# A change to a kernel

A Trainium2 kernel in raw Bass. Each change is traced through the code before it is run; then its result is given, and at the end why.

## The inputs

From the reference program:

~~~python
D_MODEL = 1024
BATCH = 1
SEQ = 128
DEPTH = 2
DEC_BATCH = 1
DEC_SEQ = 256
PAST_LEN = 128
GRID_W = 64
N_EVEN = (DEPTH + 1) // 2
N_ODD = DEPTH // 2
D_A = D_MODEL // 2
D_B = D_MODEL - D_A
A_HEADS = 4
A_DK = D_A // A_HEADS
A_DV = D_A // A_HEADS
B_HEADS = 8
B_DH = D_B // B_HEADS
NA_ROWS = 8
NA_COLS = 16
CHUNK = 32
Q_BLOCK = 128
CONV_W = 3
D_FF = ((8 * D_MODEL // 3 + 127) // 128) * 128
N_MOD = 9
AB_IN = 5 * D_A + 3 * D_B
EPS = 1e-6
LB_MAX = 1.0 - 1e-4
kernel_name = "hybrid_hgrn2_natten_shortconv_diffusion_step"
_drawn_inputs = setup_inputs
def setup_inputs(seed: int = 0) -> dict:
    key = jax.random.key(seed)
    ks = jax.random.split(key, 24)
    D = D_MODEL
    def nrm(k, shape, s):
        return jax.random.normal(k, shape, jnp.float32) * s
    return {
        'x_prompt': nrm(ks[0], (BATCH, SEQ, D), 1.0),
        'x_sample': nrm(ks[1], (DEC_BATCH, DEC_SEQ, D), 1.0),
        'c': nrm(ks[2], (DEC_BATCH, D), 1.0),
        'state_hgrn': nrm(ks[3], (DEC_BATCH, N_EVEN, 2, A_HEADS, A_DK, A_DV), 0.5),
        'cache_k': nrm(ks[4], (DEC_BATCH, N_EVEN, B_HEADS, PAST_LEN, B_DH), 1.0),
        'cache_v': nrm(ks[5], (DEC_BATCH, N_EVEN, B_HEADS, PAST_LEN, B_DH), 1.0),
        'c_ctx': nrm(ks[6], (D,), 1.0),
        'mod_w': nrm(ks[7], (DEPTH, D, N_MOD * D), D ** -0.5),
        'mod_b': nrm(ks[8], (DEPTH, N_MOD * D), 0.02),
        'norm_pre': 1.0 + nrm(ks[9], (DEPTH, 3, D), 0.02),
        'norm_post': 1.0 + nrm(ks[10], (DEPTH, 3, D), 0.02),
        'ffn_w_in': nrm(ks[11], (DEPTH, 2, D, 2 * D_FF), D ** -0.5),
        'ffn_w_out': nrm(ks[12], (DEPTH, 2, D_FF, D), D_FF ** -0.5),
        'ab_w_in': nrm(ks[13], (N_EVEN, D, AB_IN), D ** -0.5),
        'ab_w_out': nrm(ks[14], (N_EVEN, D_A + D_B, D), (D_A + D_B) ** -0.5),
        'a_lb': nrm(ks[15], (N_EVEN, 2, D_A), 1.0),
        'a_gnorm': 1.0 + nrm(ks[16], (N_EVEN, A_DV), 0.02),
        'b_rpb': nrm(ks[17], (N_EVEN, B_HEADS, 2 * NA_ROWS - 1, 2 * NA_COLS - 1), 0.1),
        'cv_w_in': nrm(ks[18], (N_ODD, D, 3 * D), D ** -0.5),
        'cv_conv': nrm(ks[19], (N_ODD, CONV_W, D), CONV_W ** -0.5),
        'cv_w_out': nrm(ks[20], (N_ODD, D, D), D ** -0.5),
    }
def setup_inputs(seed=0):
    import zlib
    import numpy as np
    out = dict(_drawn_inputs(seed))
    spreads = {}
    factors = {'norm_post': 2.95, 'a_gnorm': 4.979, 'b_rpb': 5.025}
    for name, (base, spread) in spreads.items():
        noise = np.random.default_rng([zlib.crc32(name.encode()), seed]).standard_normal(out[name].shape)
        drawn = base * np.exp(spread * noise) if base else spread * noise
        out[name] = __import__('jax').numpy.asarray(drawn.astype(out[name].dtype))
    for name, factor in factors.items():
        out[name] = (out[name] * factor).astype(out[name].dtype)
    return out
~~~

## The kernel

This version passes the check below. Parts that the changes do not touch are left out, as marked.

~~~python
from contextlib import ExitStack
import numpy as np
import concourse.bass as bass
from concourse import mybir
P = 128
D_MODEL, SEQ, DEC_SEQ, DEPTH = 1024, 128, 256, 2
NT = SEQ + DEC_SEQ
GROUPS = ((0, SEQ), (SEQ, NT))
KD = D_MODEL // P
D_FF = 2816
KF = D_FF // P
D_A = D_MODEL // 2
HEADS_A, HEADS_B, DH = 4, 8, 64
AB_IN = 8 * D_A
GRID_W, NA_COLS, NA_ROWS, ROWS = 64, 16, 8, DEC_SEQ // 64
RPB_W, RPB_H = 2 * NA_COLS - 1, 2 * NA_ROWS - 1
TOKS = NT // P
UNITS = HEADS_A * TOKS
EPS = 1e-6
LB_MAX = 1.0 - 1e-4
LEVELS = 7
PADDED = NT + 3
RING = 6
NEG = -1e30
# ... lines 25 to 27 left out
ALU = mybir.AluOpType
ACT = mybir.ActivationFunctionType
AX = mybir.AxisListType
PAR_MOD, PAR_PRE, PAR_POST, PAR_CONV, PAR_LB, PAR_GN, PAR_COND = 0, 144, 192, 240, 264, 272, 273
PAR_ROWS = 289
SUBLAYERS = (("ffn", 0), ("even", 0), ("ffn", 1), ("ffn", 2), ("odd", 0), ("ffn", 3))
HALF = (0.5, 1.0, 0.5, 0.5, 1.0, 0.5)
BETWEEN = ("modB", "modD", "modE", "modH", "modJ")
MOD_GROUPS = {"mod0": 2, "modA": 1, "modK": 1, "modL": 1, "modB": 1, "modC": 6, "modD": 1, "modE": 1, "modG": 1,
              "modH": 1, "modI": 1, "modJ": 1}
def first_group(st):
    names = list(MOD_GROUPS)
    return sum(MOD_GROUPS[n] for n in names[:names.index(st)])
MOD_BANK = [7, 6, 7, 3, 2, 6, 3, 3, 3, 3, 3, 3, 6, 6, 7, 6, 0, 6]
IN_SLOTS = {"ffn": 22, "even": 16, "odd": 12}
OUT_SLOTS = {"ffn": 12, "even": 4, "odd": 4}
def between(s):
    return first_group(BETWEEN[s - 1])
def constants():
    s = np.arange(P)[:, None]
    t = np.arange(P)[None, :]
    masks = np.zeros((P, LEVELS, P), np.int32)
    for lv in range(LEVELS):
        b = 1 << lv
        masks[:, lv] = (s // (2 * b) == t // (2 * b)) & (s // b != t // b)
# ... lines 53 to 59 left out
    def run(st, a, b):
        return [(st, n) for n in range(a, b)]
# ... lines 62 to 92 left out
def trunk(nc, x_prompt, x_sample, c, state_hgrn, cache_k, cache_v, c_ctx, mod_w, mod_b, norm_pre, norm_post,
# ... lines 94 to 98 left out
    with ctx:
        def sb(name, shape, dt=F32):
            return ctx.enter_context(nc.sbuf_tensor(name, shape, dt))
        def sem(name):
            return ctx.enter_context(nc.semaphore(name))
        X = sb("X", [P, KD, NT])
        RAW = sb("RAW", [P, RING, 8, 256])
        WH = sb("WH", [P, 4, 8, P], F32R)
        WL = sb("WL", [P, 4, 8, P], F32R)
        TT = sb("TT", [P, 4, NT])
        SQ = sb("SQ", [P, 2, NT])
        with nc.sbuf_tensor("BELOW_KPL", [P, 512], F32):
            with nc.sbuf_tensor("KPL", [P, 4, P], F32R) as KPL:
                pass
        SUMS = sb("SUMS", [P, 3 * NT])
        ACC, ROOT, RSTD = (SUMS[:, i * NT:(i + 1) * NT] for i in range(3))
        IDENT = sb("IDENT", [P, P])
        ONES = sb("ONES", [P, P])
        LMASK = sb("LMASK", [P, LEVELS, P], I32)
        WINDOW = sb("WINDOW", [P, GRID_W])
        PAR = sb("PAR", [P, NT])
        COND = sb("COND", [P, KD, 32])
        ROWS = sb("ROWS", [P, 256])
        MOD = sb("MOD", [P, 144, 2])
        CA = sb("CA", [P, 6, KD, 2])
        CC = sb("CC", [P, 6, KD, 2])
        LBT = sb("LBT", [P, 4, 8])
        SMALL = sb("SMALL", [P, 3, 4])
        STAT = sb("STAT", [P, 8, TOKS])
        W7 = sb("W7", [P, 2, 2])
        EPSC = sb("EPSC", [P, 1])
        with nc.sbuf_tensor("OUTF", [P, KD, NT], F32) as OUTF:
            pass
        HH = sb("HH", [P, KD, NT], F32R)
        HL = sb("HL", [P, KD, NT], F32R)
        MIX_WORDS = 17152
        with nc.sbuf_tensor("AH", [P, KF, NT], F32R) as AH:
            with nc.sbuf_tensor("AL", [P, KF, NT], F32R) as AL:
                pass
        with ExitStack() as over_mix:
            def under(name, *shape):
                return over_mix.enter_context(nc.sbuf_tensor(name, [P, *shape], F32R))
            BQH, BKH = under("BQH", 4, NT), under("BKH", 4, NT)
            under("BELOW_KPH", 4 * NT + 384)
            KPH = under("KPH", 4, P)
            under("BELOW_BQL", 512 + 5 * 4 * NT)
            BQL, BKL = under("BQL", 4, NT), under("BKL", 4, NT)
        MIX = sb("MIX", [P, MIX_WORDS])
        def mix(at, *shape):
            n = int(np.prod(shape))
            v = MIX[:, at:at + n]
            if len(shape) == 2:
                return v.rearrange("p (a b) -> p a b", a=shape[0])
            if len(shape) == 3:
                return v.rearrange("p (a b c) -> p a b c", a=shape[0], b=shape[1])
            return v
        W15 = 4 * NT
        AT0_BIAS = 10 * W15 + 1408
        BQ, BK, BV = mix(0, 4, NT), mix(W15, 4, NT), mix(2 * W15, TOKS, 512)
        BIAS = [mix(3 * W15, 6, GRID_W), mix(AT0_BIAS, 6, GRID_W)]
        CV = mix(3 * W15 + 896, HEADS_B, DH)
        KP = SUMS[:, 0:512].rearrange("p (a b) -> p a b", a=4)
        AT0 = 3 * W15 + 1408
        QF, KFW, FF, FB, KBW, V, G = (mix(AT0 + i * W15, 4, NT) for i in range(7))
        VT = mix(AT0 + 5 * W15, TOKS, 512)
        CKR = TT[:, :, :].rearrange("p a b -> p (a b)")[:, 0:512]
        QB = BK
        ATT = mix(2 * W15, UNITS, P)
        ST = mix(3 * W15 + 384, 8, P)
        OUTM = mix(AT0 + 2 * W15, KD, NT)
        KS = G.rearrange("p h n -> p (h n)").rearrange("p (u t) -> p u t", u=UNITS)
        KJ = TT[:, :, :].rearrange("p a b -> p (a b)")
        KTOK = TT[:, :, :].rearrange("p a b -> p (a b)")[:, 0:1024].rearrange("p (h j t) -> p h j t", h=2, j=4)
        KOUT = SQ[:, :, :].rearrange("p a b -> p (a b)")[:, 0:512]
        CB, CG = mix(0, KD, PADDED), mix(KD * PADDED, KD, PADDED)
        U = mix(2 * KD * PADDED, 2, PADDED)
        Y = mix((2 * KD + 2) * PADDED, PADDED)
        OUTC = mix((2 * KD + 3) * PADDED + 1, KD, NT)
        XS = mix(0, TOKS, D_MODEL)
        XSQ = mix(TOKS * D_MODEL, TOKS, D_MODEL)
        PS = TT[:, 0:1, :].rearrange("p a (t n) -> p (a t) n", t=3)
        bank = [ctx.enter_context(nc.psum_tensor(f"bank{i}", [P, 512], F32)) for i in range(8)]
# ... lines 181 to 231 left out
        cat_hi, cat_ready = sem("cat_hi"), sem("cat_ready")
        sig_done, prep, ks_done, qb_done, q_gated, k_joined = (
            sem(n) for n in ("sig_done", "prep", "ks_done", "qb_done", "q_gated", "k_joined"))
        diag_mm, diag_out = sem("diag_mm"), sem("diag_out")
        lvl_mm, lvl_out, lvl_q, lvl_k, lvl_t = (sem(n) for n in ("lvl_mm", "lvl_out", "lvl_q", "lvl_k", "lvl_t"))
        state_landed, state_stored = sem("state_landed"), sem("state_stored")
        k_turned, k_copied, st_mm, st_ready = sem("k_turned"), sem("k_copied"), sem("st_mm"), sem("st_ready")
# ... lines 239 to 242 left out
        def ring_at(st, j):
            return place[st, j] % RING, place[st, j] // RING
        def src_of(st, n):
            def cols(w, col, k0=0, k1=8):
                return w.rearrange("(k p) n -> p k n", p=P)[:, k0:k1, bass.ds(col, 256)]
# ... lines 248 to 262 left out
        AB_ORDER = [10, 11, 12, 13, 14, 15, 2, 3, 4, 5, 0, 1, 6, 7, 8, 9]
        def used(st, n, b):
            return 4 + 2 * (stages[st]["m"] + n) + b + 1
# ... lines 266 to 270 left out
                def half(b=b):
                    if b == 0:
                        e.wait_ge(raw_landed[p], (i + uses + 1) * 16)
                    e.wait_ge(half_used, i * 12 + (2 * m + b + 1))
                    e.activation(WH[:, (2 * m + b) % 4, 0:nk, :], RAW[:, p, 0:nk, b * P:(b + 1) * P],
                                 ACT.Copy).then_inc(half_hi, 1)
                yield_b.append(half)
            return yield_b
        def split_dve(e, st, jj, nk, i=0):
            out = []
            p, _ = ring_at(st, jj)
            m = stages[st]["m"] + jj
            for b in range(2):
                def half(b=b):
                    k = (2 * m + b) % 4
                    e.wait_ge(half_hi, i * 12 + (2 * m + b + 1))
                    e.tensor_tensor(WL[:, k, 0:nk, :], RAW[:, p, 0:nk, b * P:(b + 1) * P],
                                    WH[:, k, 0:nk, :].bitcast(F32), ALU.subtract).then_inc(half_ready, 1)
                out.append(half)
            return out
        def out_nk(st, n):
            kind = SUBLAYERS[int(st[-1])][0]
            return min(8, KF - 8 * (n % 3)) if kind == "ffn" and st.startswith("out") else 8
        def ahead(e, split, s, part, n):
            st, n2 = f"{part}{s}", n + 2
            if n2 >= stages[st]["n"]:
                if part == "out" and s == 5 or part == "in" and SUBLAYERS[s][0] == "even":
                    return [lambda: None] * 2
                st, n2 = f"in{s + 1}" if part == "out" else f"out{s}", n2 - stages[st]["n"]
            return split(e, st, n2, out_nk(st, n2))
        def ffn_pairs(e, body, after_first):
            body(0, 0)
            after_first()
            with e.Fori(0, 3) as i:
                for j in (2, 4, 6):
                    body(i, j)
            body(0, 20)
        def pe_half(e, st, jj, xh, xl, nk, out, first, last, i=0):
            H = 2 * stages[st]["m"] + jj
            e.wait_ge(half_ready, i * 12 + (H + 1))
            k = H % 4
            for kk in range(nk):
                e.matmul(out, WH[:, k, kk, :], xh(kk), start=(first and kk == 0), stop=False)
                e.matmul(out, WH[:, k, kk, :], xl(kk), start=False, stop=False)
                mm = e.matmul(out, WL[:, k, kk, :], xh(kk), start=False, stop=(last and kk == nk - 1))
            mm.then_inc(half_used, 1)
        def pe_four(e, st, outs, order, high_ready, ready, tail):
            H = 2 * stages[st]["m"]
# ... lines 319 to 345 left out
        def cols3(t):
            return t[:, 0:NT]
        hh = lambda kk: HH[:, kk, :]
        hl = lambda kk: HL[:, kk, :]
        def ab_bank(tau):
            return bank[tau % 4 if tau < 12 else tau % 3 if tau < 24 else 4 + tau % 4]
        def two_halves(t, other, at, blocks, b, left=0, right=None):
            a, z = t.rearrange("p h n -> p (h n)"), other.rearrange("p h n -> p (h n)")
            step = z.offset - a.offset + (b if right is None else right) - left
            return bass.AP(tensor=a.tensor, offset=a.offset + at + left, ap=[a.ap[0], [2 * b, blocks], [step, 2], [1, b]])
        def two_totals(t, other, at, blocks, b, left, right, n):
            a, z = t.rearrange("p h n -> p (h n)"), other.rearrange("p h n -> p (h n)")
            step = z.offset - a.offset + right - left
            return bass.AP(tensor=a.tensor, offset=a.offset + at + left, ap=[a.ap[0], [2 * b, blocks], [step, 2], [0, n]])
        def mirrored(t):
            rows = t[:, SEQ:NT].rearrange("p (r c) -> p r c", c=GRID_W)
            return rows[:, :, ::-1]
        def in_rows(t):
            return t[:, SEQ:NT].rearrange("p (r c) -> p r c", c=GRID_W)
# ... lines 365 to 367 left out
            def load(st, jj, src, nk, i=0):
                p, _ = ring_at(st, jj)
                return sp.dma_start(RAW[:, p, 0:nk, :], src).then_inc(raw_landed[p], 16)
            def wait_ring(g):
                if g >= RING:
                    kind, count = freed[g - RING]
                    if kind == "split":
                        sp.wait_ge(half_ready, 2 * count)
                    else:
                        sp.wait_ge(mod_used, count)
# ... lines 378 to 391 left out
        def _(pool):
            pool.memset(ONES[:], 1.0)
            pool.memset(COND[:], 0.0)
            pool.memset(W7[:], 1.0)
            pool.memset(EPSC[:], EPS).then_inc(const_set, 1)
            def first_splits(st):
                pool.wait_ge(half_ready, 2 * stages[st]["m"])
                for n in range(2):
                    for half in split_dve(pool, st, n, 8):
                        half()
            def half_low(st):
                pool.wait_ge(half_ready, 2 * stages[st]["m"] + 3)
                split_dve(pool, st, 1, 8)[1]()
            first_splits("in0")
            pool.dma_start(LMASK[:], level_masks).then_inc(masks_landed, 16)
            pool.dma_start(WINDOW[:], window_mask).then_inc(masks_landed, 16)
            half_low("in1")
            pool.wait_ge(masks_landed, 16 * 2)
            pool.wait_ge(h_ready, 16)
            pool.dma_start(CKR, cache_k[0, 0].rearrange("h t d -> t h d")).then_inc(ctx_landed, 16)
            pool.dma_start(CV, cache_v[0, 0].rearrange("h t d -> t h d")).then_inc(ctx_landed, 16)
            def bias_load(h):
                for j in range(2):
                    off = h * RPB_H * RPB_W + (5 - j) * RPB_W + NA_COLS - 1 - (GRID_W - 1)
                    pool.dma_start(BIAS[h % 2][64 * j:64 * j + 64], bass.AP(
                        tensor=b_rpb.tensor, offset=b_rpb.offset + off,
                        ap=[[1, GRID_W], [RPB_W, 6], [1, GRID_W]])).then_inc(bias_landed[h % 2], 16)
            bias_load(0)
            bias_load(1)
            for h in range(HEADS_B):
                pool.wait_ge(bias_landed[h % 2], 32 * (h // 2 + 1))
                pool.tensor_tensor(BIAS[h % 2], BIAS[h % 2], WINDOW[:].rearrange("p (a b) -> p a b", a=1)
                                   .broadcast_to([P, 6, GRID_W]), ALU.add).then_inc(bias_ready, 1)
                if 1 <= h < HEADS_B - 1:
                    pool.wait_ge(s_biased, 2 * h)
                    bias_load(h + 1)
            pool.wait_ge(pv_done, 24)
            pool.dma_start(ST, state_hgrn[0, 0].rearrange("w h k v -> k (w h) v")).then_inc(state_landed, 16)
            pool.wait_ge(lvl_q, 3 * LEVELS)
            first_splits("out1")
            for s in range(2, 6):
                half_low(f"in{s}")
        @block.scalar
        def _(act):
            act.dma_start(IDENT[:], identity).then_inc(setup_landed, 16)
            rows = [(PAR_MOD, mod_b.rearrange("l (t p) -> (l t) p", p=P)),
                    (PAR_PRE, norm_pre.rearrange("l j (t p) -> (l j t) p", p=P)),
                    (PAR_POST, norm_post.rearrange("l j (t p) -> (l j t) p", p=P)),
                    (PAR_CONV, cv_conv.rearrange("o w (t p) -> (o w t) p", p=P)),
                    (PAR_LB, a_lb.rearrange("o w (t p) -> (o w t) p", p=P)),
                    (PAR_GN, a_gnorm),
                    (PAR_COND, c_ctx.rearrange("(t p) -> t p", p=P)),
                    (PAR_COND + 8, c[0].rearrange("(t p) -> t p", p=P))]
            n_par = 0
            for r0, src in rows:
                done, n = 0, src.shape[0]
                while done < n:
                    tile, at = divmod(r0 + done, P)
                    k = min(n - done, P - at)
                    act.dma_start(PS[at:at + k, tile, :], src[done:done + k, :]).then_inc(setup_landed, 16)
                    done += k
                    n_par += 1
            assert n_par == 10, n_par
            xr = [x_prompt[0], x_sample[0, 0:P], x_sample[0, P:2 * P]]
            for t in range(TOKS):
                act.dma_start(XS[:, t, :], xr[t]).then_inc(x_landed, 16)
            act.wait_ge(par_ready, 1)
            act.wait_ge(const_set, 1)
            act.activation(COND[:, :, 0:2], PAR[:, PAR_COND:PAR_COND + 16].rearrange("p (g k) -> p k g", g=2),
                           ACT.Silu).then_inc(cond_ready, 1)
            act.wait_ge(lb_step, 1)
            act.activation(LBT[:, 0, :], LBT[:, 1, :], ACT.Exp).then_inc(lb_step, 1)
            def mod_rows_out(g):
                B = bank[MOD_BANK[g]]
                act.wait_ge(mod_used, 4 * g + 4)
                if g >= 1:
                    act.wait_ge(mod_turned, g)
                act.activation(ROWS[:], B[:, 0:256], ACT.Copy).then_inc(mod_rows, 1)
            def mod_cols_out(g):
                B = bank[MOD_BANK[g]]
                act.wait_ge(mod_turned, g + 1)
                act.activation(MOD[:, 8 * g:8 * g + 8, :].rearrange("p t g -> p (t g)"), B[:, 0:16],
                               ACT.Copy).then_inc(mod_cols, 1)
            def root(src, at, when):
                act.wait_ge(*when)
                act.activation(STAT[:, at, :], src, ACT.Sqrt, bias=EPSC[:, 0:1],
                               scale=1.0 / D_MODEL).then_inc(root_done, 1)
# ... lines 479 to 494 left out
            def tile_squares(s, st, n, b, d):
                act.wait_ge(half_used, used(st, n, b))
                B = bank[4 + d % 4]
# ... lines 498 to 510 left out
            def tile_scaled(s, OUT, d):
                for g, (t0, t1) in enumerate(GROUPS):
                    a = act.activation(OUT[:, d, t0:t1], bank[4 + d % 4][:, t0:t1], ACT.Copy,
                                       scale=CC[:, s, d, g:g + 1])
                a.then_inc(out_done, 1)
            def out_tile(s, OUT, st, n, b, d):
                tile_squares(s, st, n, b, d)
                tile_scaled(s, OUT, d)
# ... lines 519 to 568 left out
            def even(s):
                def proj(tau):
                    part, q = divmod(AB_ORDER[tau // 2] * 2 + tau % 2, 4)
                    if tau < 28:
                        halves_ahead = ahead(act, split_act, s, "in", tau // 2)
                    else:
                        halves_ahead = split_act(act, f"out{s}", tau // 2 - 14, 8)
                    if part in (3, 7):
                        if tau % 2 == 0:
                            return
                        dst = (VT if part == 3 else BV)[:, :, (q // 2) * 256:(q // 2) * 256 + 256]
                        act.wait_ge(half_used, used(f"in{s}", tau // 2, 1))
                        act.activation(dst[:, 0:2, :], ab_bank(tau - 1)[:].rearrange("p (t n) -> p t n", t=2),
                                       ACT.Copy).then_inc(proj_out, 1)
                        act.activation(dst[:, 2, :], ab_bank(tau)[:, 0:256], ACT.Copy).then_inc(proj_out, 1)
                        halves_ahead[0]()
                        halves_ahead[1]()
                        return
                    B = ab_bank(tau)
                    if part == 4:
                        act.wait_ge(half_used, used(f"in{s}", tau // 2, tau % 2))
                        act.wait_ge(diag_mm, 3)
                        act.activation(G[:, q, :], cols3(B), ACT.Silu).then_inc(proj_out, 1)
                        halves_ahead[tau % 2]()
                        return
                    halves_ahead[tau % 2]()
                    act.wait_ge(half_used, used(f"in{s}", tau // 2, tau % 2))
                    if part == 5:
                        act.activation(BQH[:, q, 0:SEQ], B[:, 0:SEQ], ACT.Copy)
                        act.activation(in_rows(BQH[:, q, :]), mirrored(B), ACT.Copy).then_inc(proj_out, 1)
                        return
                    if part == 6:
                        act.activation(KP[:, q, :], B[:, 0:SEQ], ACT.Copy)
                        act.activation(KPH[:, q, :], B[:, 0:SEQ], ACT.Copy)
                        act.activation(BKH[:, q, 0:DEC_SEQ], B[:, SEQ:NT], ACT.Copy).then_inc(proj_out, 1)
                        return
                    act.activation({0: QF, 1: FF, 2: FB}[part][:, q, :], cols3(B), ACT.Copy).then_inc(proj_out, 1)
                def gate_sigmoids(w):
                    z, k = (FF, FB)[w], (KFW, KBW)[w]
                    act.wait_ge(proj_out, 16 + 4 * w)
                    act.activation(k, z, ACT.Sigmoid, scale=-1.0).then_inc(sig_done, 1)
                    act.wait_ge(sig_done, 2 * w + 1)
                    act.activation(z, z, ACT.Sigmoid).then_inc(sig_done, 1)
# ... lines 612 to 627 left out
                              BV[:, 0, :].rearrange("p (h d) -> p h d", h=HEADS_B)).then_inc(v_stored, 16)
                g0 = first_group("modC")
                for step in range(24 + 3):
                    u = step
                    if u < 24:
                        act.wait_ge(s_max, 2 * u + 2)
                        if u >= 4:
                            act.wait_ge(p_turned, u - 3)
                        n = P if u % 3 == 0 else NT
                        act.activation(TT[:, u % 4, 0:n], bank[4 + u % 2][:, 0:n], ACT.Exp,
                                       bias=SMALL[:, 0, u % 4:u % 4 + 1], scale=DH ** -0.5,
                                       accum_out=SMALL[:, 1, u % 4:u % 4 + 1]).then_inc(s_exp, 1)
                    if step % 4 == 1 and step > 1:
                        mod_cols_out(g0 + step // 4 - 1)
                    u = step - 2
                    if 0 <= u < 24:
                        n = P if u % 3 == 0 else NT
                        act.wait_ge(p_turned, u + 1)
                        if u == 0:
                            act.wait_ge(k_stored, 16)
                        if u >= 2:
                            act.wait_ge(pv_done, u - 1)
                        act.activation(SQ[:, u % 2, 0:n], bank[6][:, 0:n], ACT.Copy).then_inc(p_copied, 1)
                    u = step - 3
                    if 0 <= u < 24 and u % 6 == 5:
                        act.wait_ge(pv_done, u + 1)
                        act.activation(BQ[:, u // 6, 0:SEQ], bank[7][:, 0:SEQ], ACT.Copy)
                        act.activation(in_rows(BQ[:, u // 6, :]), mirrored(bank[7]), ACT.Copy).then_inc(ob_done, 1)
                    if step % 4 == 0 and step > 0:
                        mod_rows_out(g0 + step // 4 - 1)
                    if step < 24 and step % 2 == 0:
                        proj(12 + step // 2)
                    if step in (7, 15):
                        gate_sigmoids(step // 8)
                def join(lv):
                    b = 1 << lv
                    for j in range(3):
                        if lv:
                            act.wait_ge(lvl_k, 3 * (lv - 1) + j + 1)
                        act.activation(KJ[:, 512 * j:512 * j + 512].rearrange("p (m w i) -> p m w i", w=2, i=b),
                                       two_halves(KFW, KBW, 512 * j, 256 // b, b), ACT.Copy).then_inc(k_joined, 1)
                act.wait_ge(prep, 18)
                for lv in range(LEVELS):
                    join(lv)
                    proj(24 + lv)
                proj(31)
                for ht in range(4):
                    act.activation(HH[:, 4 + ht, :], BQ[:, ht, :], ACT.Copy).then_inc(cat_hi, 1)
                for h in range(HEADS_A):
                    act.wait_ge(k_turned, h + 1)
                    if h >= 2:
                        act.wait_ge(st_mm, h - 1)
                    act.activation(KTOK[:, h % 2].rearrange("p j t -> p (j t)"), bank[5][:],
                                   ACT.Copy).then_inc(k_copied, 1)
                def head_root(h):
                    act.wait_ge(o_stat, h + 1)
                    if h >= 1:
                        act.wait_ge(o_step, 3 * (h - 1) + 1)
                    act.activation(ROOT[:], cols3(bank[h]), ACT.Sqrt, bias=EPSC[:, 0:1],
                                   scale=1.0 / P).then_inc(o_root, 1)
                for h in range(HEADS_A):
                    act.wait_ge(st_ready, 4 * h + 4)
                    if h == 0:
                        act.wait_ge(st_ready, 4 * HEADS_A)
                        for w in range(2):
                            act.dma_start(state_new[0, 0, w].rearrange("h k v -> k h v"),
                                          (KFW, KBW)[w][:, :, 0:P]).then_inc(state_stored, 16)
                    act.wait_ge(o_mm, h + 1)
                    if h >= 2:
                        act.wait_ge(o_stat, h - 1)
                    act.activation(SQ[:, h % 2, :], cols3(bank[h]), ACT.Square).then_inc(o_sq, 1)
                    act.activation(FF[:, h, :], cols3(bank[h]), ACT.Copy).then_inc(o_copied, 1)
                    if h == 1:
                        head_root(0)
                for h in range(1, HEADS_A + 1):
                    if h < HEADS_A:
                        head_root(h)
                    if h >= 1:
                        act.wait_ge(o_step, 3 * h)
                        act.activation(HH[:, h - 1, :], FF[:, h - 1, :], ACT.Copy).then_inc(cat_hi, 1)
                act.wait_ge(state_stored, 32)
                for n in range(3):
# ... lines 710 to 769 left out
        def _(dve):
# ... lines 771 to 807 left out
            def one_over(at, n):
                dve.wait_ge(root_done, n)
                dve.reciprocal(STAT[:, at + 1, :], STAT[:, at, :]).then_inc(rstd_done, 1)
            def scaled(s, d):
                if d >= 2:
                    dve.wait_ge(h_hi, 8 * s + d - 1)
                    dve.wait_ge(h_full, 8 * s + d - 1)
                dve.tensor_tensor(TT[:, d % 2, :], X[:, d, :], cols3(bank[5]), ALU.mult).then_inc(h_scaled, 1)
            def full(s, d):
                dve.wait_ge(h_scaled, 8 * s + d + 1)
                if d >= 2:
                    dve.wait_ge(h_ready, 8 * s + d - 1)
                for g, (t0, t1) in enumerate(GROUPS):
                    x = dve.tensor_scalar(TT[:, 2 + d % 2, t0:t1], TT[:, d % 2, t0:t1], CA[:, s, d, g:g + 1],
                                          MOD[:, 24 * s + d, g:g + 1], ALU.mult, ALU.add)
                x.then_inc(h_full, 1)
            def low(s, d):
                dve.wait_ge(h_full, 8 * s + d + 1)
                dve.wait_ge(h_hi, 8 * s + d + 1)
                dve.tensor_tensor(HL[:, d, :], TT[:, 2 + d % 2, :], HH[:, d, :].bitcast(F32),
                                  ALU.subtract).then_inc(h_ready, 1)
# ... lines 829 to 850 left out
            def scale_y(s, OUT, d):
                dve.wait_ge(row_bcast, 2 * s + 2)
                dve.wait_ge(out_done, 4 + 8 * s + d + 1)
                dve.tensor_tensor(OUT[:, d, :], OUT[:, d, :], cols3(bank[4]), ALU.mult).then_inc(y_scaled, 1)
            def add_y(OUT, d, n):
                dve.wait_ge(y_scaled, n)
                dve.tensor_tensor(X[:, d, :], X[:, d, :], OUT[:, d, :], ALU.add).then_inc(x_new, 1)
# ... lines 858 to 935 left out
            def even(s):
                def proj(tau):
                    halves_ahead = ahead(dve, split_dve, s, "in", tau // 2)
                    if AB_ORDER[tau // 2] // 2 not in (3, 7):
                        halves_ahead[tau % 2]()
                    elif tau % 2:
                        halves_ahead[0]()
                        halves_ahead[1]()
                def proj_low(tau):
                    part, q = divmod(AB_ORDER[tau // 2] * 2 + tau % 2, 4)
                    B = bank[tau % 4]
                    dve.wait_ge(proj_out, tau + 1)
                    if part == 5:
                        dve.tensor_tensor(BQL[:, q, 0:SEQ], B[:, 0:SEQ], BQH[:, q, 0:SEQ].bitcast(F32), ALU.subtract)
                        dve.tensor_tensor(in_rows(BQL[:, q, :]), mirrored(B), in_rows(BQH[:, q, :].bitcast(F32)),
                                          ALU.subtract).then_inc(proj_lo, 1)
                    else:
                        dve.tensor_tensor(KPL[:, q, :], B[:, 0:SEQ], KPH[:, q, :].bitcast(F32), ALU.subtract)
                        dve.tensor_tensor(BKL[:, q, 0:DEC_SEQ], B[:, SEQ:NT], BKH[:, q, 0:DEC_SEQ].bitcast(F32),
                                          ALU.subtract).then_inc(proj_lo, 1)
                ticks = [0]
                def tick(x):
                    x.then_inc(prep, 1)
                    ticks[0] += 1
                def gate(t, w, k=False):
                    for h in range(HEADS_A):
                        lb, one_less = LBT[:, 2, 4 * w + h:4 * w + h + 1], LBT[:, 3, 4 * w + h:4 * w + h + 1]
                        if k:
                            tick(dve.tensor_scalar(t[:, h, :], t[:, h, :], one_less, None, ALU.mult))
                        else:
                            tick(dve.tensor_scalar(t[:, h, :], t[:, h, :], one_less, lb, ALU.mult, ALU.add))
                def clamp(t):
                    dve.wait_ge(prep, ticks[0])
                    tick(dve.tensor_scalar(t, t, 1e-30, None, ALU.max))
# ... lines 970 to 980 left out
                for step in range(24 + 1):
# ... lines 982 to 1007 left out
                    if step in (9, 17):
                        w = step // 8 - 1
                        dve.wait_ge(sig_done, 2 * w + 2)
                        gate((FF, FB)[w], w)
                    if step in (10, 18):
                        gate((KFW, KBW)[step // 8 - 1], step // 8 - 1, k=True)
                    if step in (11, 19):
                        clamp((FF, FB)[step // 8 - 1])
                    if step % 4 == 2 and 6 <= step < 26:
                        coefficients(g0 + step // 4 - 1)
# ... lines 1018 to 1021 left out
                for j in range(3):
                    dve.tensor_tensor(flat(G, j), flat(KFW, j), flat(KBW, j), ALU.add).then_inc(ks_done, 1)
                dve.wait_ge(proj_out, 24)
                for j in range(3):
                    dve.tensor_tensor(flat(QB, j), flat(QF, j), flat(FB, j), ALU.mult).then_inc(qb_done, 1)
                dve.wait_ge(pv_done, 24)
                dve.wait_ge(v_stored, 16)
                for j in range(3):
                    dve.wait_ge(diag_mm, j + 1)
                    dve.tensor_copy(ATT[:, 4 * j:4 * j + 4, :].rearrange("p u t -> p (u t)"),
                                    bank[j][:]).then_inc(diag_out, 1)
                    dve.wait_ge(qb_done, j + 1)
                    dve.tensor_tensor(flat(QF, j), flat(QF, j), flat(FF, j), ALU.mult).then_inc(q_gated, 1)
                coefficients(g0 + 5)
                def cat_lo(ht):
                    dve.wait_ge(cat_hi, ht + 1)
                    dve.tensor_tensor(HL[:, 4 + ht, :], BQ[:, ht, :], HH[:, 4 + ht, :].bitcast(F32),
                                      ALU.subtract).then_inc(cat_ready, 1)
                def totals(lv, j):
                    b = 1 << lv
                    dve.wait_ge(lvl_k, 3 * lv + j + 1)
                    dve.wait_ge(lvl_q, 3 * lv + j + 1)
                    left, right = (two_totals(FF, FB, 512 * j, 256 // b, b, at, at, 1) for at in (0, b))
                    dve.tensor_tensor(left, left, right, ALU.mult).then_inc(lvl_t, 1)
                for lv in range(LEVELS):
                    b = 1 << lv
                    for j in range(3):
                        dve.wait_ge(lvl_mm, 3 * lv + j + 1)
                        if lv == 0:
                            dve.wait_ge(diag_out, j + 1)
                        else:
                            dve.wait_ge(lvl_out, 3 * (lv - 1) + j + 1)
                            dve.wait_ge(lvl_t, 3 * (lv - 1) + j + 1)
                        mask = LMASK[:, lv:lv + 1, :].broadcast_to([P, 4, P])
                        dve.copy_predicated(ATT[:, 4 * j:4 * j + 4, :], mask,
                                            bank[j][:].rearrange("p (u t) -> p u t", u=4)).then_inc(lvl_out, 1)
                        if lv == 0:
                            dve.wait_ge(q_gated, j + 1)
                        k = two_halves(KFW, KBW, 512 * j, 256 // b, b)
                        dve.tensor_tensor(k, k, two_totals(FF, FB, 512 * j, 256 // b, b, b, 0, b),
                                          ALU.mult).then_inc(lvl_k, 1)
                        q = two_halves(QB, QF, 512 * j, 256 // b, b)
                        dve.tensor_tensor(q, q, two_totals(FB, FF, 512 * j, 256 // b, b, b, 0, b),
                                          ALU.mult).then_inc(lvl_q, 1)
                        if j:
                            totals(lv, j - 1)
                    if 1 <= lv <= 4:
                        split_dve(dve, f"in{s}", 14 + (lv - 1) // 2, 8)[(lv - 1) % 2]()
                    totals(lv, 2)
                for ht in range(4):
                    cat_lo(ht)
                dve.wait_ge(state_landed, 16)
                dve.wait_ge(lvl_t, 3 * LEVELS)
                for h in range(HEADS_A):
                    dve.wait_ge(st_mm, h + 1)
                    B = bank[3 + h % 2]
                    for w in range(2):
                        k, f = (KFW, KBW)[w], (FF, FB)[w]
                        unit = 1 + w
                        dve.tensor_copy(k[:, h, 0:P], B[:, 256 * w:256 * w + P]).then_inc(st_ready, 1)
                        dve.scalar_tensor_tensor(k[:, h, P:2 * P], ST[:, 4 * w + h, :], f[:, h, unit * P:unit * P + 1],
                                                 B[:, 256 * w + P:256 * w + 256], ALU.mult, ALU.add) \
                            .then_inc(st_ready, 1)
                def head_lo(h):
                    dve.wait_ge(cat_hi, 4 + h + 1)
                    dve.tensor_tensor(HL[:, h, :], FF[:, h, :], HH[:, h, :].bitcast(F32),
                                      ALU.subtract).then_inc(cat_ready, 1)
                dve.wait_ge(proj_out, 32)
                for h in range(HEADS_A):
                    dve.wait_ge(o_root, h + 1)
                    dve.reciprocal(RSTD[:], ROOT[:]).then_inc(o_step, 1)
                    if h:
                        head_lo(h - 1)
                    dve.wait_ge(o_step, 3 * h + 1)
                    dve.tensor_tensor(FF[:, h, :], FF[:, h, :], RSTD[:], ALU.mult).then_inc(o_step, 1)
                    dve.wait_ge(o_step, 3 * h + 2)
                    dve.scalar_tensor_tensor(FF[:, h, :], FF[:, h, :], PAR[:, PAR_GN:PAR_GN + 1], G[:, h, :],
                                             ALU.mult, ALU.mult).then_inc(o_step, 1)
                head_lo(HEADS_A - 1)
# ... lines 1101 to 1112 left out
                def conv_lo(d):
                    dve.wait_ge(cat_hi, 8 + d + 1)
                    dve.wait_ge(conv_done, d + 1)
                    for g, (t0, t1) in enumerate(GROUPS):
                        x = dve.tensor_tensor(HL[:, d, t0:t1], CG[:, d, t0 + 1 + g:t1 + 1 + g],
                                              HH[:, d, t0:t1].bitcast(F32), ALU.subtract)
                    x.then_inc(cat_ready, 1)
# ... lines 1120 to 1187 left out
        def _(pe):
# ... lines 1189 to 1213 left out
            def mod_turn(g):
                pick = IDENT[:].rearrange("p (q r) -> p q r", r=32)[:, :, 0:2]
                B = bank[MOD_BANK[g]]
                pe.wait_ge(mod_rows, g + 1)
                for h in range(2):
                    mm = pe.matmul(B[:, 8 * h:8 * h + 8].rearrange("p (q g) -> p q g", g=2),
                                   ROWS[:, h * P:(h + 1) * P], pick, start=True, stop=True)
                mm.then_inc(mod_turned, 1)
            def mod_group(st):
                mod_pair(st, 0)
                mod_pair(st, 2)
            def sums(B, src, weights, columns, opens=False, closes=False):
                for t in range(TOKS):
                    mm = pe.matmul(B[:, columns(t)], src[:, t * P:(t + 1) * P], weights(t),
                                   start=opens and t == 0, stop=closes and t == TOKS - 1)
                return mm
            def spread(B, at):
                for t in range(TOKS):
                    mm = pe.matmul(B[:, t * P:(t + 1) * P], STAT[:, at, t:t + 1].broadcast_to([P, P]), IDENT[:],
                                   start=True, stop=True)
                mm.then_inc(row_bcast, 1)
            def first_four(s):
                steps = pe_four(pe, f"in{s}", [cols3(bank[b]) for b in range(4)], range(KD),
                                lambda kk: pe.wait_ge(h_hi, 8 * s + kk + 1),
                                lambda kk: pe.wait_ge(h_ready, 8 * s + kk + 1), 2)
                next(steps)
                if s:
                    mod_pair(BETWEEN[s - 1], 2, range(2 if SUBLAYERS[s - 1][0] == "ffn" else 5, KD))
                for _ in steps:
                    pass
# ... lines 1244 to 1296 left out
                def quarter_pair(i, jj):
                    for j in jj:
                        r = j % 3
                        for b in range(2):
                            t = (2 * (j // 3) + b) % 4
                            if r == 0:
                                pe.wait_ge(out_done, i * 4 + (8 * s + 2 * (j // 3) + b + 1))
                            if b == 0:
                                pe.wait_ge(act_ready, 2 + 22 * f + min(8 * r + 8, KF))
                            pe_half(pe, st, 2 * j + b, lambda kk: AH[:, 8 * r + kk, :],
                                    lambda kk: AL[:, 8 * r + kk, :], out_nk(st, j), cols3(bank[4 + t]),
                                    r == 0, r == 2, i)
# ... lines 1309 to 1322 left out
            def out_four(s, order, ready):
                pe.wait_ge(out_done, 8 * s + 4)
                return pe_four(pe, f"out{s}", [cols3(bank[4 + b]) for b in range(4)], order, ready, ready, 1)
            def out_small(s):
                for n in range(2, 4):
                    for b in range(2):
                        d = 2 * n + b
                        pe.wait_ge(out_done, 8 * s + d + 1)
                        pe_half(pe, f"out{s}", d, hh, hl, 8, cols3(bank[4 + d % 4]), True, True)
            def even(s):
                def proj(tau):
                    if tau in (24, 25):
                        pe.wait_ge(s_exp, tau - 1)
                    elif tau == 26:
                        pe.wait_ge(p_copied, 24)
                    elif tau == 27:
                        pe.wait_ge(ob_done, 4)
                    else:
                        pe.wait_ge(proj_out, tau - 2 if tau in range(15, 24) else tau - 3)
                    if tau in range(4, 12):
                        pe.wait_ge(proj_lo, tau - 3)
                    part = AB_ORDER[tau // 2] // 2
                    if part not in (3, 7):
                        pe_half(pe, f"in{s}", tau, hh, hl, 8, cols3(ab_bank(tau)), True, True)
                        return
                    j = tau // 2
                    H = 2 * (stages[f"in{s}"]["m"] + j)
                    k = H % 4
                    pe.wait_ge(half_ready, H + 2)
                    for t in ((0, 1), (2,))[tau % 2]:
                        out = ab_bank(tau)[:, (t % 2) * 256:(t % 2) * 256 + 256].rearrange("p (b n) -> p b n", b=2)
                        tok = slice(t * P, (t + 1) * P)
                        for kk in range(KD):
                            pe.matmul(out, HH[:, kk, tok], WH[:, k:k + 2, kk, :], start=(kk == 0), stop=False)
                            pe.matmul(out, HL[:, kk, tok], WH[:, k:k + 2, kk, :], start=False, stop=False)
                            mm = pe.matmul(out, HH[:, kk, tok], WL[:, k:k + 2, kk, :], start=False,
                                           stop=(kk == KD - 1))
                    if tau % 2:
                        mm.then_inc(half_used, 2)
# ... lines 1362 to 1380 left out
                for step in range(24 + 3):
                    u = step
                    if u < 24:
                        h, i = divmod(u, 3)
                        ht, pb = h // 2, DH * (h % 2)
                        S = bank[4 + u % 2]
# ... lines 1387 to 1423 left out
                                mm = pe.matmul(out if first == 0 else out[:, ::-1, :], v, two, start=(t == 0),
                                               stop=(t == 2))
                            mm.then_inc(pv_done, 2)
                    if step < 24 and step % 2 == 0:
                        proj(12 + step // 2)
                    elif step < 24:
                        if step == 1:
                            pe.wait_ge(proj_out, 12)
                        mod_pair("modC", 2 * (step // 2))
                    if step % 4 == 0 and step > 0:
                        mod_turn(g0 + step // 4 - 1)
                def unit(t, u):
                    return t[:, u // TOKS, (u % TOKS) * P:(u % TOKS + 1) * P]
                pe.wait_ge(proj_out, 24)
                for j in range(3):
                    pe.wait_ge(ks_done, j + 1)
                    for u in range(4 * j, 4 * j + 4):
                        mm = pe.matmul(bank[j][:, (u % 4) * P:(u % 4 + 1) * P], KS[:, u, :], unit(QF, u),
                                       start=True, stop=True)
                    mm.then_inc(diag_mm, 1)
                proj(24)
                for lv in range(LEVELS):
                    b = 1 << lv
                    for j in range(3):
                        if lv == 0:
                            pe.wait_ge(diag_out, j + 1)
                            pe.wait_ge(q_gated, j + 1)
                        else:
                            pe.wait_ge(lvl_out, 3 * (lv - 1) + j + 1)
                            pe.wait_ge(lvl_q, 3 * (lv - 1) + j + 1)
                        pe.wait_ge(k_joined, 3 * lv + j + 1)
                        for u in range(4 * j, 4 * j + 4):
                            mm = pe.matmul(bank[j][:, (u % 4) * P:(u % 4 + 1) * P],
                                           KJ[:, P * u:P * u + P],
                                           two_halves(QB, QF, P * u, 64 // b, b), start=True, stop=True)
                        mm.then_inc(lvl_mm, 1)
                    proj(25 + lv)
                pe.wait_ge(proj_out, 32)
                pe.wait_ge(lvl_q, 3 * LEVELS)
                for h in range(HEADS_A + 1):
                    if h < HEADS_A:
                        if h >= 1:
                            pe.wait_ge(k_copied, h)
                        for j, (k, blk) in enumerate(((KFW, 0), (KFW, 1), (KBW, 0), (KBW, 2))):
                            mm = pe.transpose(bank[5][:, j * P:(j + 1) * P], k[:, h, blk * P:(blk + 1) * P], IDENT[:])
                        mm.then_inc(k_turned, 1)
                    g = h - 1
                    if g >= 0:
                        pe.wait_ge(k_copied, g + 1)
                        if g >= 2:
                            pe.wait_ge(st_ready, 4 * (g - 1))
                        for j, blk in enumerate((0, 1, 0, 2)):
                            mm = pe.matmul(bank[3 + g % 2][:, j * P:(j + 1) * P], KTOK[:, g % 2, j, :],
                                           VT[:, blk, g * P:(g + 1) * P], start=True, stop=True)
                        mm.then_inc(st_mm, 1)
                pe.wait_ge(mod_cols, first_group("modD"))
                def head_stat(h):
                    pe.wait_ge(o_copied, h + 1)
                    pe.matmul(cols3(bank[h]), ONES[:], SQ[:, h % 2, :], start=True, stop=True).then_inc(o_stat, 1)
                for h in range(HEADS_A):
                    pe.wait_ge(st_ready, 4 * h + 4)
                    O = bank[h]
                    for t in range(TOKS):
                        out = O[:, t * P:(t + 1) * P]
                        terms = [(VT[:, t, h * P:(h + 1) * P], ATT[:, TOKS * h + t, :])]
                        if t > 0:
                            first = (ST[:, h, :], KFW[:, h, P:2 * P])
                            last = (ST[:, 4 + h, :], KBW[:, h, P:2 * P])
                            terms.append((first[t - 1], QF[:, h, t * P:(t + 1) * P]))
                            terms.append((last[2 - t], QB[:, h, t * P:(t + 1) * P]))
                        for n, (l, r) in enumerate(terms):
                            mm = pe.matmul(out, l, r, start=(n == 0), stop=(n == len(terms) - 1))
                    mm.then_inc(o_mm, 1)
                    if h >= 1:
                        head_stat(h - 1)
                def cat_wait(kk):
                    pe.wait_ge(cat_ready, kk - 4 + 1 if kk >= 4 else 4 + kk + 1)
# ... lines 1501 to 1554 left out
_INS = ['x_prompt', 'x_sample', 'c', 'state_hgrn', 'cache_k', 'cache_v', 'c_ctx', 'mod_w', 'mod_b', 'norm_pre',
        'norm_post', 'ffn_w_in', 'ffn_w_out', 'ab_w_in', 'ab_w_out', 'a_lb', 'a_gnorm', 'b_rpb', 'cv_w_in',
        'cv_conv', 'cv_w_out']
_OUTS = [(1, 128, 1024), (1, 256, 1024), (1, 1, 2, 4, 128, 128), (1, 1, 8, 128, 64), (1, 1, 8, 128, 64)]
def kernel(**inputs):
# ... lines 1560 to 1565 left out
    for name, a in given.items():
        arrays[f"in_{name}"] = a
        args.append(nc.dram_tensor(f"in_{name}", a.shape, mybir.dt.from_np(a.dtype), kind="ExternalInput").ap())
    for i, shape in enumerate(_OUTS):
        args.append(nc.dram_tensor(f"out_{i}", shape, F32, kind="ExternalOutput").ap())
# ... lines 1571 to 1574 left out
~~~

## The check

Each version is built for the chip and then run in the instruction-level simulator with its race detector on. The run must end, and the outputs must be finite and agree with the reference within bounds. A version can fail by a data race, a semaphore race, a deadlock, NaN or inf, wrong values, a read of memory that it has not written, or a refusal by the build. The simulator fills memory that was never written with NaN and refuses most reads of bytes that still belong to an earlier tile.

## Change 1, to the kernel above

~~~diff
--- before.py
+++ after.py
@@ -427,6 +427,18 @@
                     bias_load(h + 1)
             pool.wait_ge(pv_done, 24)
             pool.dma_start(ST, state_hgrn[0, 0].rearrange("w h k v -> k (w h) v")).then_inc(state_landed, 16)
+            for lv in range(LEVELS):
+                b = 1 << lv
+                for j in range(3):
+                    pool.wait_ge(k_joined, 3 * lv + j + 1)
+                    if lv:
+                        pool.wait_ge(lvl_t, 3 * (lv - 1) + j + 1)
+                    else:
+                        pool.wait_ge(ks_done, j + 1)
+                        pool.wait_ge(q_gated, j + 1)
+                    k = two_halves(KFW, KBW, 512 * j, 256 // b, b)
+                    pool.tensor_tensor(k, k, two_totals(FF, FB, 512 * j, 256 // b, b, b, 0, b),
+                                       ALU.mult).then_inc(lvl_k, 1)
             pool.wait_ge(lvl_q, 3 * LEVELS)
             first_splits("out1")
             for s in range(2, 6):
@@ -663,6 +675,7 @@
                     b = 1 << lv
                     for j in range(3):
                         if lv:
+                            act.wait_ge(lvl_mm, 3 * (lv - 1) + j + 1)
                             act.wait_ge(lvl_k, 3 * (lv - 1) + j + 1)
                         act.activation(KJ[:, 512 * j:512 * j + 512].rearrange("p (m w i) -> p m w i", w=2, i=b),
                                        two_halves(KFW, KBW, 512 * j, 256 // b, b), ACT.Copy).then_inc(k_joined, 1)
@@ -1057,9 +1070,6 @@
                                             bank[j][:].rearrange("p (u t) -> p u t", u=4)).then_inc(lvl_out, 1)
                         if lv == 0:
                             dve.wait_ge(q_gated, j + 1)
-                        k = two_halves(KFW, KBW, 512 * j, 256 // b, b)
-                        dve.tensor_tensor(k, k, two_totals(FF, FB, 512 * j, 256 // b, b, b, 0, b),
-                                          ALU.mult).then_inc(lvl_k, 1)
                         q = two_halves(QB, QF, 512 * j, 256 // b, b)
                         dve.tensor_tensor(q, q, two_totals(FB, FF, 512 * j, 256 // b, b, b, 0, b),
                                           ALU.mult).then_inc(lvl_q, 1)
~~~

### Trace

1. The hunks, in order.
 - Pool: after the ST load, a new loop over 7 levels and 3 chunks. It waits on `k_joined`, then on `lvl_t` (or on `ks_done` and `q_gated` at level 0), multiplies KFW/KBW in place by FF/FB totals, and increments `lvl_k`.
 - ACT `join`: gains `act.wait_ge(lvl_mm, 3 * (lv - 1) + j + 1)`. It touches KJ (TT) and reads KFW/KBW.
 - DVE level loop: the in-place k product and its `lvl_k` increment are removed. `copy_predicated`, the q product and `totals` stay.

2. Legality of the Pool operands. KFW, KBW, FF and FB are views of MIX, in SBUF and fp32. Pool touches no PSUM here. The patterns are partition, blocks, 2 and b; at level 0 that is 256, 2, 1, and at level 6 it is 4, 2, 64. The steps between tensors are a few thousand words. At level 6, chunk 2, the last word is 1024 + 3*128 + 127 = 1535, inside 1536. Each Q7 core works on its own 16 partitions and the product is per partition, so no cross-core read arises.

3. Inputs at level 0. Are FF, FB, KFW and KBW complete? ACT runs `act.wait_ge(prep, 18)` before join(0). Each direction gives 4 gate ticks, 4 k ticks and 1 clamp tick, so 18 covers both. Pool waits for `k_joined` 1, 2, 3, which follow that wait. DVE also reads KFW/KBW for the G sum; `pool.wait_ge(ks_done, j + 1)` holds the overwrite until chunk j is read. Closed.

4. Does Pool overwrite k before ACT has copied it? At level 3, chunk 1, Pool waits for `k_joined` 3*3+1+1 = 11, and the join of that chunk makes it 11. At level 6, chunk 2, it is 21. The copy is finished in each case. Pool's read of its own previous product is ordered too: join(lv) waited for `lvl_k` of the level before.

5. Totals. The k product at level lv reads FF[2bm+b] and FB[2bm]. `totals` writes FF[2bm] and FB[2bm].
 - Same level: `dve.wait_ge(lvl_k, 3 * lv + j + 1)` inside `totals` holds the write until Pool has read.
 - Next level: Pool at level 1, chunk 0 waits for `lvl_t` 1, made by totals(0, 0). At level 6, chunk 2 it waits for 18, made by totals(5, 2).
 The remaining accesses by DVE's q product to FF/FB are reads. Closed.

6. KJ reuse. Formerly `lvl_k` implied `lvl_mm`, since DVE waited for the matmul before its product. Pool does not wait for `lvl_mm`, so join(1) chunk 0 could overwrite KJ too early. The added `act.wait_ge(lvl_mm, 1)` covers it, and at level 6, chunk 2 the value is 18, which is level 5's last matmul group. Closed by the new wait.

7. Could the three engines lock?
 - Level 0: ACT joins after `prep`. PE multiplies after `k_joined`, `diag_out` and `q_gated`. Pool multiplies after `k_joined`, `ks_done` and `q_gated`. DVE takes `lvl_mm`, then the q product, and totals(0, 0) waits for `lvl_k` 1, which Pool gives independently of DVE's later work.
 - Level 1: join(1) needs `lvl_mm` 1..3 and `lvl_k` 1..3, none of which needs level 1.
 - Weight splits: DVE's split at level 1 needs half n=14. Tau 24 and 25 have part 3, so ACT issues both halves in proj(25), after join(1). That proj waits for PE's proj(25), which comes after the level 0 matmuls. This chain does not contain totals(1, 2), which is behind the split.
 - Level 3 has the same form: proj(27) follows join(3), which needs `lvl_k` 9, and Pool's level 2 needs `lvl_t` 6.
 - Level 0 on Pool comes after `pv_done` 24 and after the bias loop, both finished before DVE's diagonal copies.
 No cycle appears.

8. Semaphore ownership. `lvl_k` now has a single incrementing engine, Pool, with 21 increments in chunk order. Its waiters are join (up to 18) and `totals` (up to 21). No second engine can meet a threshold.

9. Which readers of KFW/KBW relied on DVE's queue order? After the levels, PE runs `pe.wait_ge(proj_out, 32)` and `pe.wait_ge(lvl_q, 3 * LEVELS)`, then transposes `k[:, h, blk * P:(blk + 1) * P]` for KFW and KBW. Before the change, DVE issued each k product ahead of its q product, so `lvl_q` 21 covered `lvl_k` 21. The product is now on Pool. Does `lvl_q` 21 still imply it?

10. DVE at level 6: chunk 0 makes `lvl_q` 19. Chunk 1 makes `lvl_q` 20, then totals(6, 0) waits for `lvl_k` 19. Chunk 2 makes `lvl_q` 21, and only after that does totals(6, 1) wait for `lvl_k` 20, with totals(6, 2) waiting for 21. So `lvl_q` 21 implies `lvl_k` 19 and no more.

11. Does `proj_out` 32 supply the rest? ACT reaches proj(31) after join(6), whose waits are `lvl_k` 3*5+j+1 = 16, 17, 18. It says nothing about level 6.

12. Words touched. For h=0 the flat range is 0..383, in chunk 0, covered by `lvl_k` 19. For h=1, KFW block 1 is 384+128 = 512..639 and KBW block 2 is 640..767, both in chunk 1. Pool's level 6, chunk 1 product writes KFW 512..575 and KBW 704..767 (the right half of 640..767). For h=2, KBW block 2 starts at 1024, in chunk 2, written by the product that makes `lvl_k` 21. The waits between are `k_copied` 1 and 2. ACT's copies for those wait only for `k_turned`, which PE makes itself. Nothing carries `lvl_k` 20 or 21 to PE. Pool writes and PE reads these SBUF words unordered.

13. Could something else order them? DVE's `dve.wait_ge(lvl_t, 3 * LEVELS)` is behind `lvl_k` 21, but it guards only the state copies, and PE's first wait on `st_ready` is at g=2, `pe.wait_ge(st_ready, 4)`, after the h=1, 2 and 3 transposes have been issued. It is too late. The Trainium skill on the architecture states that engines run in parallel and synchronise only through semaphores, so no implicit order exists.

14. Remaining consumer: Pool's `first_splits("out1")` follows the products in its queue and touches WL, not k.

15. Weighing. The level loop is guarded on KJ, FF/FB and k. The exit is not: PE's transposes for h=1 onward are guarded by `lvl_q` 21, which no longer covers the last two k products. Whether the values would happen to be ready is a matter of timing, but the ordering is absent on every schedule. The forecast is a data race on KFW/KBW between Pool's level 6 product and PE's transpose.

Verdict before the run: it fails with a data race (chance of passing: 7 in 100).

### Result

The version failed with a data race.

~~~text
RaceCondition: Single-core race (core 0)
READ(MIX) without proper synchronization with prior op WRITE(MIX) which is Pool instruction #63, but this READ is only synchronized with Pool instructions through #62.
Prior Instruction I-800 :  PL TensorTensor wait:S[lvl_t]>=17 out=[dt.float32@MIX_set+8064:[[17152, 128], [128, 4], [4672, 2], [1, 64]]] in=[dt.float32@MIX_set+8064:[[17152, 128], [128, 4], [4672, 2], [1, 64]], dt.float32@MIX_set+9664:[[17152, 128], [128, 4], [1472, 2], [0, 64]]] op=AluOpType.mult  update:S[lvl_k]++1
Current Instruction I-9718 :  PE Matmult out=[dt.float32@bank5_set+128:[[512, 128], [1, 128]]] in=[dt.float32@IDENT_set:[[128, 128], [1, 128]], dt.float32@MIX_set+8064:[[17152, 128], [1, 128]]] start_tensor_calc=True stop_tensor_calc=True is_transpose=True tile_size=(128, 128) tile_position=(0, 0) 
~~~

## Trying a fix

Steps 9 to 12 found this fault. The prior op, waiting for `lvl_t` 17, is Pool's level 6, chunk 1 product, which makes `lvl_k` 20. PE's read at MIX+8064 is KFW block 1 of h=1, covered only through Pool #62, chunk 0's product and `lvl_k` 19. PE needs `lvl_k` 21 before its transposes.

~~~diff
--- before.py
+++ after.py
@@ -1471,4 +1471,5 @@
                 pe.wait_ge(proj_out, 32)
                 pe.wait_ge(lvl_q, 3 * LEVELS)
+                pe.wait_ge(lvl_k, 3 * LEVELS)
                 for h in range(HEADS_A + 1):
                     if h < HEADS_A:
~~~

Pool makes exactly 7 * 3 = 21 increments of `lvl_k`, in queue order, so the wait covers every k product before the first transpose. None of Pool's products needs PE work beyond the level loop, so no cycle arises. DVE's state copies already follow `lvl_k` 21 through `totals`, and ACT's FF copies follow `st_ready`. The remaining risk is a fault in a left-out line, or one that this race hid. Chance of passing: 91 in 100.

The patched version passed the check.

The run confirms that PE's wait for `lvl_k` 21 closes the race and that the level loop still ends; the patched version was not run on a chip. The patch cures the fault and keeps the product on Pool. It gives up some overlap: the h=0 transposes need only `lvl_k` 19, and the h=1 transposes only 20. The wait could be split inside the transpose loop, with 19 before h=0, 20 before h=1 and 21 before h=2; that form was not run.

## Why change 1 failed

An increment on a compute instruction, like those of `lvl_q` here, vouches for its own engine's compute up to it and for what that engine had waited for before it, not for another engine's work that it had not waited for. Before the change DVE issued each k product ahead of its q product on one in-order queue, so `lvl_q` 21 covered them all. The Trainium skill's architecture page gives the rule: engines run in parallel and synchronise only through semaphores. A chip would be exposed to stale or half-written k, depending on timing (not run).

The trace in hindsight. The forecast was right. Steps 9, 10 and 12 decided it, and they hold. Step 13 holds too: the `st_ready` wait at g=2 follows the transposes for h=1, 2 and 3.

The questions of steps 2 and 7 close for build and simulator: the patched version keeps the Pool operands and the same chain of waits, and adds one PE wait. The KBW exposure at h=2 in step 12 is the same missing order, and the one wait for 21 covers it.

To carry over. When a product moves from one engine to another, list every later access to its words that was guarded by a different semaphore, of the old engine or of an engine that waited on it, and recount what that semaphore still implies at the value waited for, especially at the loop's exit.
